# A change to a kernel

A Trainium2 kernel in raw Bass. Each change is traced through the code before it is run; then its result is given, and at the end why.

## The inputs

From the reference program:

~~~python
D_MODEL = 1024
BATCH = 1
SEQ = 256
DEPTH = 2
PLE_DIM = 256
N_MIXERS = 2
D_FF = 2816
FFN_HALF = 0.5
MLA_HEADS = 16
MLA_Q_RANK = 512
MLA_KV_RANK = 256
MLA_NOPE = 64
MLA_ROPE = 32
MLA_V = 64
ROPE_THETA = 10000.0
FOX_HEADS = 16
FOX_HEAD_DIM = 64
Q_BLOCK = 128
EPS = 1e-6
N_MLA_LAYERS = (DEPTH + N_MIXERS - 1) // N_MIXERS
N_FOX_LAYERS = DEPTH // N_MIXERS
DEPTH_2 = 1
BRANCH_W = D_MODEL // 2
POOL_WINDOWS = (2, 4, 8, 16)
N_POOL_GROUPS = len(POOL_WINDOWS)
POOL_GROUP_W = BRANCH_W // N_POOL_GROUPS
DILATED_GROUPS = ((128, 1), (512, 4), (2048, 16))
N_ATT_GROUPS = len(DILATED_GROUPS)
HEAD_DIM = 64
HEADS_PER_GROUP = BRANCH_W // HEAD_DIM
N_ATT_HEADS = N_ATT_GROUPS * HEADS_PER_GROUP
QKV_W = N_ATT_HEADS * HEAD_DIM
NUM_BUCKETS = 32
MAX_DISTANCE = 1024
IN_W = 2 * BRANCH_W + 3 * QKV_W + BRANCH_W + 2 * D_MODEL
RMS_EPS = 1e-6
NEG_INF = -1e30
_drawn_inputs = setup_inputs
def setup_inputs(seed=0):
    out = dict(first_inputs(seed))
    for name, value in second_inputs(seed + 1).items():
        if name != "x":
            out[name + "_2"] = value
    return out
def setup_inputs(seed=0):
    import zlib
    import numpy as np
    out = dict(_drawn_inputs(seed))
    spreads = {}
    factors = {'mla_g_q_lat': 3.292,
     'mla_g_qn': 3.404,
     'mla_g_kn': 3.43,
     'fox_g_qn': 3.068,
     'fox_g_kn': 2.706,
     'norm_gain_2': 3.971,
     'b_gate_2': 28.701,
     'rel_bias_2': 4.641,
     'pool_scale_2': 3.137}
    for name, (base, spread) in spreads.items():
        noise = np.random.default_rng([zlib.crc32(name.encode()), seed]).standard_normal(out[name].shape)
        drawn = base * np.exp(spread * noise) if base else spread * noise
        out[name] = __import__('jax').numpy.asarray(drawn.astype(out[name].dtype))
    for name, factor in factors.items():
        out[name] = (out[name] * factor).astype(out[name].dtype)
    return out
~~~

## The kernel

This version passes the check below. Parts that the changes do not touch are left out, as marked.

~~~python
from contextlib import ExitStack
import numpy as np
import concourse.bass as bass
from concourse import mybir
F32 = mybir.dt.float32
F32R = mybir.dt.float32r
BF16 = mybir.dt.bfloat16
I32 = mybir.dt.int32
ALU = mybir.AluOpType
ACT = mybir.ActivationFunctionType
AX = mybir.AxisListType.X
P = 128
S = 256
NT = S // P
D = 1024
DK = D // P
FF = 2816
FCH = FF // 256
PLE = 256
H = 16
QR, KVR, ROPE, NOPE = 512, 256, 32, 64
DQ = NOPE + ROPE
LAT = QR + KVR + ROPE
HD = 64
G3, H8 = 3, 8
NH2 = G3 * H8
EPS = 1e-6
RING = 4
GC = 2048
NEG = -1.0e30
DILATED = ((128, 1), (512, 4), (2048, 16))
POOL_WINDOWS = (2, 4, 8, 16)
G_LAYER, G_QLAT, G_KVLAT, G_NORM2, G_POOL = 32, 64, 68, 70, 78
NORM_GAIN = [0, 8, 16, 24, 32, 40, 48, 56, G_NORM2]
B2_CHUNKS = [("a_in", 0), ("q", 0), ("k", 0), ("v", 0), ("q", 1), ("k", 1), ("v", 1), ("q", 2), ("k", 2),
             ("v", 2), ("a_gate", 0), ("b_gp", 0), ("g", 0), ("g", 1), ("g", 2), ("g", 3)]
B2_COL = {"a_in": 0, "a_gate": 512, "q": 1024, "k": 2560, "v": 4096, "b_gp": 5632, "g": 6144}
B2_FILL = [0, 1, 2, 3, 4, 5, 6, 7, 8, 9, 10, 12, 14, 16, 17, 19]
B2_POOL, B2_MIX, B2_YAT, B2_YBT, B2_PA, B2_PB, B2_OUT = 11, 13, 15, 18, 20, 22, 24
B2_QKV = [(1, 2, 3), (4, 5, 6), (7, 8, 9)]
# ... lines 41 to 47 stand in the diff
NRUN = 7 + 2
TAB = NRUN * 128
def plan():
    sizes = {
        "norm": (0, 0, (1, 1, 1, 1), (4, 4, 4, 4)),
        "ffn": (33, 13, (0, 0, 0, 0), (0, 0, 0, 0)),
        "mla": (14, 12 + H, (H // 2 + 2, H // 2 + 2, H + 2, H), (H + 2, H + 2, H + 2, H)),
        "fox": (17, 9, (H, H, H, H // 2 + 3), (H, H, H, H // 2 + 3)),
        "ple": (5, 4, (0, 0, 0, 0), (0, 0, 0, 0)),
        "b2": (40, 26, tuple([n + 2 * (b == 3) for b, n in enumerate(U_FILLS)]),
               tuple([n + 2 * (b == 3) for b, n in enumerate(U_FILLS)])),
    }
    order = [("n0", "norm"), ("f0", "ffn"), ("n1", "norm"), ("mla", "mla"), ("n2", "norm"),
             ("f1", "ffn"), ("n3", "norm"), ("p0", "ple"), ("n4", "norm"), ("f2", "ffn"), ("n5", "norm"),
             ("fox", "fox"), ("n6", "norm"), ("f3", "ffn"), ("n7", "norm"), ("p1", "ple"), ("n8", "norm"),
             ("b2", "b2")]
    g = q = 0
    f, r = [0] * 4, [0] * 4
    at = {}
    for name, kind in order:
        at[name] = (g, q, tuple(f), tuple(r))
        dg, dq, df, dr = sizes[kind]
        g, q = g + dg, q + dq
        f = [a + b for a, b in zip(f, df)]
        r = [a + b for a, b in zip(r, dr)]
    return at, g
PLAN, NGROUPS = plan()
QUAD = 32
BATCHES = ((0, 3), (3, 6), (6, 9), (9, 11))
BATCH_PART = {3: (0, 0, 5), 4: (0, 5, 10), 5: (0, 10, 16), 6: (1, 0, 5), 7: (1, 5, 10), 8: (1, 10, 16),
              9: (2, 0, 5), 10: (2, 5, 10), 11: (2, 10, 16), 12: (3, 0, 4), 13: (3, 4, 8), 14: (3, 8, 12), 15: (3, 12, 16)}
EARLY_A = 2
def heads_at():
    before = {"mla": (1, 1, 1, 0), "fox": (0, 0, 0, 3), "b2": (0, 0, 0, 2)}
    return {n: tuple([a + b for a, b in zip(PLAN[n][x], before[n])] for x in (2, 3)) for n in before}
HEADS = heads_at()
S_FILL = 10
OT_READS = tuple(HEADS["mla"][1][b] + H for b in range(4))
OT_FILLS = tuple(HEADS["mla"][0][b] + (H // 2, H // 2, H, H)[b] for b in range(4))
SHARE_FILLS = (2, 2, 1, 1)
B2_END = tuple(HEADS["b2"][1][b] + U_FILLS[b] + SHARE_FILLS[b] for b in range(4))
PAIRS = H // 2
# ... lines 90 to 100 left out
def build(nc, I, out):
    with ExitStack() as ctx:
        def sem(name):
            return ctx.enter_context(nc.semaphore(name))
# ... lines 105 to 218 left out
        pr2 = x("pr2", [P, 2, 512])
        pT2 = x("pT2", [P, 2, 512])
        win = x("win", [P, 2, 1024])
        prow = pr2[0:1, 0, 0:S]
# ... lines 223 to 246 left out
        M = ctx.enter_context(nc.psum_tensor("misc", [P, 4, 512], F32))
# ... lines 248 to 263 left out
        raw_in = [sem(f"raw_in{i}") for i in range(RING)]
        piece_in = [sem(f"piece_in{i}") for i in range(DK + 2)]
        piece_hi = sem("piece_hi")
        piece_lo = sem("piece_lo")
        warm_set = sem("warm_set")
        hi_done = sem("hi_done")
        lo_done = sem("lo_done")
        w_used = sem("w_used")
        acc_ready = sem("acc_ready")
        acc_read = [sem(f"acc_read{i}") for i in range(2)]
        m_ready = [sem(f"m_ready{i}") for i in range(4)]
        m_read = [sem(f"m_read{i}") for i in range(4)]
        proj_ready = sem("proj_ready")
        h_added = sem("h_added")
        sq_done = sem("sq_done")
        rstd_done = sem("rstd_done")
        xh_done = sem("xh_done")
        silu_done = sem("silu_done")
        turned_done = sem("turned_done")
        ah_done = sem("ah_done")
        al_done = sem("al_done")
        gate_done = sem("gate_done")
        lat_sq = sem("lat_sq")
        lat_rstd = sem("lat_rstd")
        lh_done = sem("lh_done")
        kv_ready = sem("kv_ready")
        h_half = sem("h_half")
        out_half = sem("out_half")
        sq_half = sem("sq_half")
        early_y = sem("early_y")
        hi_half = sem("hi_half")
        lo_half = sem("lo_half")
        heads_sq = sem("heads_sq")
        heads_ss = sem("heads_ss")
        heads_rstd = sem("heads_rstd")
        heads_ready = sem("heads_ready")
        q_rotated = sem("q_rotated")
        max_done = sem("max_done")
        exp_done = sem("exp_done")
        rin_done = sem("rin_done")
        forget_exp = sem("forget_exp")
        forget_in = sem("forget_in")
# ... lines 306 to 311 stand in the diff
        angles = sem("angles")
        sines = sem("sines")
        v_step = sem("v_step")
        p_step = sem("p_step")
        win_in = [sem(f"win_in{i}") for i in range(2)]
        bg_in = sem("bg_in")
        h_out = sem("h_out")
        hp_in = sem("hp_in")
        b2_small = sem("b2_small")
        combine_in = sem("combine_in")
        combine_exp = sem("combine_exp")
        shares = sem("shares")
        share_wide = sem("share_wide")
        yb_done = sem("yb_done")
        mg_done = sem("mg_done")
        fg_in = sem("fg_in")
        y_done = sem("y_done")
        y_out = sem("y_out")
        def acc_reads(q):
            return 2 * (q // 2) + 2
        def tile_ready(eng, q, t, g, i=0, di=0):
            if t == 0 or g is None:
                eng.wait_ge(acc_ready, q + 1 + di * i)
            else:
                eng.wait_ge(w_used, g + 1 + 2 * di * i)
        def columns(g):
            gm, gx = PLAN["mla"][0], PLAN["fox"][0]
            if g in (gm, gm + 1):
                return 4 * (LAT - QR)
            if g - gm in MLA_Q:
                return 4 * 4 * DQ
            return DK * H if g == gx + 2 else GC
        def forget_weights(g):
            return wh[:, g % RING, 0:2 * DK * H].rearrange("p (k u n) -> p k u n", k=DK, u=2)
        block = ctx.enter_context(nc.Block())
        def by_position(a):
            return out[0].rearrange("(j a) n -> a j n", a=RES)[a]
        def copy_kv(eng, fill, t, n):
            src = acc(fill, t).rearrange("p (h d) -> p h d", d=NOPE + HD)
            dk = kn[:, t, :].rearrange("p (h d) -> p h d", d=DQ)[:, 4 * n:4 * n + 4, 0:NOPE]
            dv = vn[:, t, 4 * n * HD:4 * (n + 1) * HD].rearrange("p (h d) -> p h d", d=HD)
            for dst, part in ((dk, src[:, :, 0:NOPE]), (dv, src[:, :, NOPE:])):
                if eng is nc.scalar:
                    c = nc.scalar.activation(dst, part, ACT.Copy, scale=lrs[:, 1, t:t + 1])
                else:
                    c = nc.vector.tensor_scalar(dst, part, lrs[:, 1, t:t + 1], None, ALU.mult)
            c.then_inc(acc_read[fill % 2], 1)
        @block.sync
        def _(sp):
# ... lines 361 to 365 left out
            def fetch(g, parts, i=0):
                room(g, i)
                for dst, src in parts:
                    sp.dma_start(dst, src).then_inc(raw_in[g % RING], 16)
            def tall(g, w, row, col, n=512):
                dst = raw[:, g % RING, 0:4 * n].rearrange("p (k n) -> p k n", k=4)
                src = w[row:row + 512, col:col + n].rearrange("(k p) n -> p k n", p=P)
                fetch(g, [(dst[:, 2 * j:2 * j + 2, :], src[:, 2 * j:2 * j + 2, :]) for j in range(2)])
            def wide(g, w, row, col=0):
                dst = raw[:, g % RING, :].rearrange("p (k n) -> p k n", k=2)
                src = w[row:row + 256, col:col + D].rearrange("(k p) n -> p k n", p=P)
                fetch(g, [(dst[:, j:j + 1, :], src[:, j:j + 1, :]) for j in range(2)])
            def gate_up(g, w, k, c, i=0):
                dst = raw[:, g % RING, :].rearrange("p (k u n) -> p k u n", k=4, u=2)
                fetch(g, [(dst[:, :, j, :], w[512 * k:512 * k + 512, bass.ds(c * 256 + j * FF, 256)]
# ... lines 381 to 429 left out
            for n, c in enumerate(FOX_CHUNKS):
                for k in range(2):
                    tall(g + fox_group(n) + k, I["fox_w_in"][0], 512 * k, 512 * c)
                if n == 0:
                    dst = raw[:, (g + 2) % RING, 0:DK * H].rearrange("p (k n) -> p k n", k=DK)
                    src = I["fox_w_in"][0][:, 3 * D:3 * D + H].rearrange("(k p) n -> p k n", p=P)
                    fetch(g + 2, [(dst[:, 4 * j:4 * j + 4, :], src[:, 4 * j:4 * j + 4, :]) for j in range(2)])
# ... lines 437 to 440 left out
            g = PLAN["b2"][0]
# ... lines 442 to 453 left out
        def rows_ready(eng, r, t):
# ... lines 455 to 459 left out
            else:
                q = {1: PLAN["f0"][1] + 12, 2: PLAN["mla"][1] + 11 + H, 3: PLAN["f1"][1] + 12,
                     5: PLAN["f2"][1] + 12, 6: PLAN["fox"][1] + 8, 7: PLAN["f3"][1] + 12,
                     9: PLAN["b2"][1] + B2_OUT + 1}[r]
# ... lines 464 to 481 left out
        OH = {"mla": 0, "fox": 2, "b2": 2 + PAIRS}
        @block.tensor
        def _(pe):
# ... lines 485 to 496 left out
            def open_m(b, reads):
                if reads:
                    pe.wait_ge(m_read[b], reads)
            def products(dst, hi, lo, rhs_h, rhs_l, first, last):
                pe.matmul(dst, hi, rhs_h, start=first, stop=False)
                pe.matmul(dst, hi, rhs_l, start=False, stop=False)
                return pe.matmul(dst, lo, rhs_h, start=False, stop=last)
# ... lines 504 to 564 left out
            def turn(b, cols, src, rows=P, m=ident):
                return pe.transpose(M[0:rows, b, cols], src, m[:, :])
            def turn_rows(name, t, rows=h, opened=None):
                rd = opened or PLAN[name][3]
                for b in (2 * t, 2 * t + 1):
                    open_m(b, rd[b])
                for k in range(DK):
                    o = (k // 2) * P
                    mm = turn(2 * t + k % 2, slice(o, o + P), rows[:, t, k * P:(k + 1) * P])
# ... lines 574 to 583 left out
            def turn_half(name, t, n):
                b = 2 * t + n
                open_m(b, PLAN[name][3][b])
                for k in range(4 * n, 4 * n + 4):
                    o = (k % 4) * P
                    mm = turn(b, slice(o, o + P), h[:, t, k * P:(k + 1) * P])
# ... lines 590 to 615 left out
            def opening():
                def turn_quarter(n):
                    pe.wait_ge(x_in[n], 16)
                    for t in range(NT):
                        if n >= 2:
                            pe.wait_ge(m_read[2 * t + n % 2], 2)
                        for k in (2 * n, 2 * n + 1):
                            b, i = place(0, k, t)
                            mm = turn(b, slice(i * P, (i + 1) * P), h[:, t, k * P:(k + 1) * P])
# ... lines 625 to 679 left out
            def heads(ready):
                base = HEADS["mla"][1]
                sq = PLAN["mla"][1] + S_FILL
                def turned(i):
                    ready(i)
                    tb, tn = i % 2, i // 2
                    open_m(tb, base[tb] + 2 * tn)
                    for t in range(NT):
                        turn(tb, slice(t * P, (t + 1) * P), qn[:, t, i * DQ:(i + 1) * DQ], DQ)
                    for t in range(NT):
                        mm = turn(tb, slice(S + t * P, S + (t + 1) * P), kn[:, t, i * DQ:(i + 1) * DQ], DQ)
# ... lines 691 to 705 left out
                def probabilities(j):
                    pe.wait_ge(acc_read[(sq + j) % 2], acc_reads(sq + j))
                    open_m(2, base[2] + j)
                    for n in range(3):
                        mm = turn(2, slice(n * P, (n + 1) * P), probs[:, j % 2, n * P:(n + 1) * P])
                    mm.then_inc(m_ready[2], 1)
                def values(j):
                    pe.wait_ge(m_read[2], base[2] + j + 1)
                    open_m(3, base[3] + j)
# ... lines 715 to 761 left out
            def turn_first(k):
                pe.wait_ge(m_read[3], HEADS["mla"][1][3] + 2 * k + 2)
# ... lines 764 to 767 left out
            def first_products(k, part):
# ... lines 769 to 772 left out
                for n in range(2):
                    s, w = o_slot(k, n)
                    dst = acc(q + 10 + H + n, 0)
                    if part == 0:
# ... lines 777 to 779 left out
                        pe.matmul(dst, hi, wh[:, s, w], start=k == 0, stop=False)
                    if part == n:
                        pe.matmul(dst, hi, wl[:, s, w], start=False, stop=False)
# ... lines 783 to 793 left out
            def turn_behind(b, blocks):
                k = blocks[-1][1]
                pe.wait_ge(m_read[3], HEADS["mla"][1][3] + 2 * k + 2)
                open_m(b, OT_READS[b])
                for n, (t, k) in enumerate(blocks):
                    mm = turn(b, slice(n * P, n * P + P), hn[:, t, k * P:(k + 1) * P])
# ... lines 800 to 831 left out
            def turn_latents(ks, fill):
                pe.wait_ge(acc_read[fill % 2], acc_reads(fill))
                for k in ks:
                    if k % 2 == 0:
                        open_m(k // 2, r[k // 2])
                    for t in range(NT):
                        o = (k % 2) * S + t * P
                        mm = turn(k // 2, slice(o, o + P), lat[:, t, k * P:(k + 1) * P])
# ... lines 840 to 939 left out
            hr = HEADS["fox"][1]
            def even(i):
                if i < PAIRS:
# ... lines 943 to 945 left out
                    for b, src in enumerate((qf, kf)):
                        open_m(b, hr[b] + 2 * i)
                        for t in range(NT):
                            mm = turn(b, slice(t * P, (t + 1) * P), src[:, t, i * P:(i + 1) * P])
                        mm.then_inc(m_ready[b], 1)
                j = i - 2
                if 0 <= j < PAIRS:
# ... lines 953 to 955 left out
                    pe.wait_ge(m_read[2], hr[2] + 2 * j + 1)
                    pe.wait_ge(m_read[3], hr[3] + j + 1)
# ... lines 958 to 967 left out
            def odd(i, between=None):
                if i < PAIRS:
                    for b in range(2):
                        pe.wait_ge(m_read[b], hr[b] + 2 * i + 1)
# ... lines 972 to 984 left out
                if 0 <= j < PAIRS:
                    for lane in (1, 0):
                        pe.wait_ge(lane_ready[lane], j + 1)
                        open_m(2 + lane, hr[2 + lane] + (2 - lane) * j)
                        for n in range(3):
                            mm = turn(2 + lane, slice(n * P, (n + 1) * P), prf[:, j % 2, lane, n * P:(n + 1) * P])
# ... lines 991 to 1006 left out
            for n in range(1, 6):
                fill = q + fox_fill(n)
                open_acc(fill)
                for k in range(2):
                    w = fox_group(n) + k
                    wait_group(g + w)
                    for half in range(2):
# ... lines 1014 to 1024 left out
                        if (w, half) == (3, 0):
                            pe.wait_ge(acc_read[(q + 1) % 2], acc_reads(q + 1))
                            open_m(3, r[3])
# ... lines 1028 to 1031 left out
                        if (w, half) == (4, 1):
                            pe.wait_ge(forget_in, 2)
                            open_m(3, r[3] + 1)
# ... lines 1035 to 1038 left out
                        if (w, half) == (5, 0):
                            open_m(3, r[3] + 2)
                            turn(3, slice(0, P), fl[:, 0, :, :].rearrange("p t h -> p (t h)"), NT * H)\
                                .then_inc(m_ready[3], 1)
            def o_rows(j, t, halves=(0, 1)):
                s = (g + 13 + j // 2) % RING
                if t == 0:
                    wait_group(g + 13 + j // 2)
                    pe.wait_ge(m_read[2], hr[2] + 2 * j + 2)
                for n in halves:
                    if j == 0:
                        open_tile(q + 7 + n, t)
                    w = slice((j % 2) * D + n * 512, (j % 2) * D + (n + 1) * 512)
                    mm = products(acc(q + 7 + n, t), oh[:, j, t * P:(t + 1) * P], ol[:, j, t * P:(t + 1) * P],
                                  wh[:, s, w], wl[:, s, w], j == 0, j == DK - 1)
                    if j == DK - 1 and t == 0:
                        mm.then_inc(acc_ready, 1)
                if t == NT - 1 and j % 2:
                    mm.then_inc(w_used, 1)
            o_rows(0, 0, (0,))
            odd(FOX_REST // 2, lambda: o_rows(0, 0, (1,)))
            for n in range(FOX_REST + 1, 2 * PAIRS + 3):
                (odd if n % 2 else even)(n // 2)
                o_rows((n - FOX_REST) // 2, (n - FOX_REST) % 2)
            o_rows(6, 0)
            o_rows(7, 0)
            o_rows(6, 1)
            turn_h("n6", 6)()
            o_rows(7, 1)
            ffn("f3", "n6", 6, "n7", 7)
            ple("p1", "n7", 7, "n8", 8)
            g, q, f, r = PLAN["b2"]
            hr = HEADS["b2"][1]
            def qkv_of(n, grp, t, head, w):
                return qkv[:, grp % 2, n, t, head * HD:head * HD + w]
            def even(i):
                if i < NU:
                    grp, n = UNITS[i]
                    for c in B2_QKV[grp][0:2]:
                        fill = q + B2_FILL[c]
                        pe.wait_ge(acc_read[fill % 2], acc_reads(fill))
                    heads_ = [2 * n] if grp == 0 else [4 * n, 4 * n + 2]
                    for b in range(2):
                        open_m(b, r[b] + 2 * i)
                        for m, head in enumerate(heads_):
                            for t in range(NT):
                                o = (2 * m + t) * P
                                mm = turn(b, slice(o, o + P), qkv_of(b, grp, t, head, P))
# ... lines 1087 to 1098 stand in the diff
                        pe.wait_ge(m_read[b], r[b] + 2 * i + 1)
                    grp = UNITS[i][0]
                    n, w = (2, S) if grp == 0 else (4, P)
                    for m in range(n):
                        for lane in range(2):
                            rows = slice(HD * lane, HD * lane + HD)
                            kc = slice(0, S) if grp == 0 else slice(m * P, m * P + P)
                            mm = pe.matmul(M[:, lane, m * w:m * w + w], qT2[rows, m * P:m * P + P], kT2[rows, kc],
                                           start=True, stop=True)
                            if m == n - 1:
                                mm.then_inc(m_ready[lane], 1)
# ... lines 1110 to 1117 stand in the diff
                        for kt in range(NT):
                            for lane in range(2):
                                rows = slice(HD * lane, HD * lane + HD)
                                mm = pe.matmul(M[rows, 2, 0:S], qkv_of(2, grp, kt, 2 * n + lane, HD),
                                               pT2[:, lane, :].rearrange("p (t k q) -> p t k q", t=NT, k=NT)[:, :, kt, :],
                                               start=kt == 0, stop=kt == 1)
                    else:
                        for pair_ in range(2):
                            for t in range(NT):
                                o = (2 * pair_ + t) * P
                                for lane in range(2):
                                    rows = slice(HD * lane, HD * lane + HD)
                                    mm = pe.matmul(M[rows, 2, o:o + P], qkv_of(2, grp, t, 4 * n + 2 * pair_ + lane, HD),
                                                   pT2[:, lane, o:o + P], start=True, stop=True)
                    mm.then_inc(m_ready[2], 1)
            def attend(w):
                i = (w - U_FIRST) // 2
                if 0 <= i <= NU:
                    (odd if (w - U_FIRST) % 2 else even)(i)
            def turn_shares(j):
                pe.wait_ge(share_wide, j + 1)
                for b in (2 * (j % 2), 2 * (j % 2) + 1):
                    open_m(b, hr[b] + U_FILLS[b] + j // 2)
                    for k in range(2):
                        for t in range(NT):
                            o, c = k * S + t * P, (2 * (b % 2) + k) * P
                            mm = turn(b, slice(o, o + P), wide[j][:, t, c:c + P])
                    mm.then_inc(m_ready[b], 1)
            def turn_fill(fill, rows):
                open_acc(fill)
                for k in range(4):
                    for t in range(NT):
                        o = (k % 2) * S + t * P
                        mm = pe.transpose(acc(fill, k // 2)[:, o:o + P], rows[:, t, k * P:(k + 1) * P], ident[:, :])
                mm.then_inc(acc_ready, 1)
            for c in range(len(B2_CHUNKS)):
                open_acc(q + B2_FILL[c])
                if c == 0:
                    pe.wait_ge(h_half, 2)
                    turn_half("n8", 1, 0)
                    rows_ready(pe, 8, 0)
                    turn_half("n8", 0, 1)
                for k in range(2):
# ... lines 1161 to 1165 left out
                    if w == 1:
                        pe.wait_ge(rstd_done, NT * 9)
                        open_m(3, r[3])
                        by_rest = ident[:, :].rearrange("p (j a) -> p a j", a=RES)
                        for n in range(NT):
                            dst = M[0:1, 3, n * P:(n + 1) * P].rearrange("p (a t j) -> p a t j", a=2, t=NT)
                            for t in range(NT):
                                mm = pe.matmul(dst[:, :, t, :], rstd[:, t:t + 1], by_rest[:, 2 * n:2 * n + 2, :],
                                               start=True, stop=True)
                        mm.then_inc(m_ready[3], 1)
                    if w == 2:
                        open_m(3, r[3] + 1)
# ... lines 1178 to 1231 left out
            def turn_merged(t):
                pe.wait_ge(mg_done, t + 1)
                turn_rows("b2", t, mg, B2_END)
# ... lines 1235 to 1251 left out
        def _(act):
# ... lines 1253 to 1447 left out
            def heads():
                f, _ = HEADS["mla"]
# ... lines 1450 to 1535 left out
            hf, hr = HEADS["fox"]
            def even(i):
                if i < PAIRS:
                    act.wait_ge(m_ready[0], hf[0] + 2 * i + 1)
# ... lines 1540 to 1547 left out
                if 0 <= i - 2 < PAIRS:
                    j = i - 2
                    act.wait_ge(m_ready[2], hf[2] + 2 * j + 2)
                    act.activation(oh[:, j, :], M[:, 2, 0:S], ACT.Copy).then_inc(oh_done, 1)
            def odd(i):
                j = i - 1
                if 0 <= j < PAIRS:
                    act.wait_ge(m_ready[3], hf[3] + j + 1)
                    act.activation(pTf[:, 1, :], M[:, 3, 0:3 * P], ACT.Copy).then_inc(m_read[3], 1)
                if i < PAIRS:
                    for lane in range(2):
                        act.wait_ge(m_read[lane], hr[lane] + 2 * i + 2)
# ... lines 1560 to 1605 left out
            g, q, f, r = PLAN["b2"]
            hf = HEADS["b2"][0]
            def even(i):
                if i < NU:
                    n = 256 if UNITS[i][0] == 0 else 512
                    act.wait_ge(m_ready[0], hf[0] + 2 * i + 1)
                    act.activation(qT2[:, 0:n], M[:, 0, 0:n], ACT.Copy, scale=HD ** -0.5).then_inc(m_read[0], 1)
                if i:
                    act.wait_ge(m_ready[3], hf[3] + i)
                    act.activation(pT2[:, 1, :], M[:, 3, :], ACT.Copy).then_inc(m_read[3], 1)
            def odd(i):
                if i < NU:
                    grp, n = UNITS[i]
                    for lane in range(2):
                        act.wait_ge(max_done, H + 2 * i + lane + 1)
                        for m in range(2 if grp == 0 else 4):
# ... lines 1622 to 1626 left out
                            e = act.activation(pr2[:, lane, cols], pr2[:, lane, cols], ACT.Exp,
                                               bias=nmx[:, t, j:j + 1], accum_out=rs[:, t, j:j + 1])
                        e.then_inc(exp_done, 1)
            def attend(w):
                i = (w - U_FIRST) // 2
                if 0 <= i <= NU:
                    (odd if (w - U_FIRST) % 2 else even)(i)
            def scaledp(t):
                act.wait_ge(m_read[3], HEADS["b2"][1][3])
# ... lines 1636 to 1690 left out
            for b in range(4):
                if b == 2:
                    split_to(g + 40)
                act.wait_ge(m_ready[b], hf[b] + U_FILLS[b] + SHARE_FILLS[b] + 1)
# ... lines 1695 to 1708 left out
        def _(dve):
# ... lines 1710 to 1849 left out
            def ffn(name, r, after):
# ... lines 1851 to 1860 left out
                def turned_blocks(n):
# ... lines 1862 to 1865 left out
                    for m in range(first, last):
                        i, o = m % 4, m // 4
                        src = a_n[QUAD * i:QUAD * i + QUAD, batch % 2, :, 0:256 * (b - a)]
                        dst = aT[QUAD * o:QUAD * o + QUAD, 2 * a:2 * b, :]
                        e = dve.transpose(dst.rearrange("p c (t i r) -> p t c i r", t=NT, i=4)[:, :, :, i, :],
                                          src.rearrange("p t (c o r) -> p t c o r", o=4, r=QUAD)[:, :, :, o, :])
# ... lines 1872 to 1992 left out
            def heads():
                f, r = HEADS["mla"]
# ... lines 1995 to 2146 left out
            hf, hr = HEADS["fox"]
# ... lines 2148 to 2172 left out
            def even(i):
                if i < PAIRS:
                    dve.wait_ge(m_ready[1], hf[1] + 2 * i + 1)
# ... lines 2176 to 2191 left out
            def odd(i):
                if i < PAIRS:
                    if i >= 2:
                        dve.wait_ge(m_ready[3], hf[3] + i - 1)
                    if i == 0:
                        dve.wait_ge(decay_in, 16 * NT)
                    for lane in range(2):
                        head = 2 * i + lane
                        dve.wait_ge(m_ready[lane], hf[lane] + 2 * i + 2)
# ... lines 2201 to 2209 left out
                if 0 <= j < PAIRS:
                    dve.wait_ge(m_ready[2], hf[2] + 2 * j + 1)
# ... lines 2212 to 2223 left out
            for t in range(NT):
                e = dve.scalar_tensor_tensor(fl[:, 0, t, :], M[:, 3, 2 * t * H:(2 * t + 1) * H], scaled(5, t), bf[:, :],
                                             ALU.mult, ALU.add)
            link(e)
            for t in range(NT):
                e = dve.scalar_tensor_tensor(fl[:, 0, t, :], M[:, 3, (2 * t + 1) * H:2 * (t + 1) * H], rstd[:, t:t + 1],
                                             fl[:, 0, t, :], ALU.mult, ALU.add)
            e.then_inc(m_read[3], 1)
            for n in range(1, 6):
                m = n - n // 3
                for k in range(2):
                    w = fox_group(n) + k
                    attend((w, 0))
                    split_to(g + w + 3)
                    if w == 3:
                        dve.wait_ge(forget_exp, 3)
                        for t in range(NT):
                            dve.scalar_tensor_tensor(fl[:, 2, t, :], fl[:, 0, t, :], 0.0, fl[:, 1, t, :],
                                                     ALU.min, ALU.subtract).then_inc(forget_in, 1)
                    if w == 4:
                        dve.wait_ge(m_ready[3], f[3] + 2)
                        dve.tensor_copy(fl[:, 0, :, :], M[:, 3, 0:2 * H].rearrange("p (t h) -> p t h", t=NT))\
                           .then_inc(m_read[3], 1)
                    if w == 5:
                        dve.wait_ge(m_ready[3], f[3] + 3)
                        dve.tensor_copy(crows[:, :], M[0:NT * H, 3, 0:P]).then_inc(m_read[3], 1)
                    attend((w, 1))
                if n % 3 < 2:
                    sum_heads(m)
                    split_to(g + w + 4)
                    scale_heads(m)
            for n in range(FOX_REST, 2 * PAIRS + 4):
                (odd if n % 2 else even)(n // 2)
            matrix_out(g + 13, q + 7, 6, "n6")
            ffn("f3", 6, "n7")
            ple("p1", "n7", 7, "n8")
            g, q, _, _ = PLAN["b2"]
            hf, hr = HEADS["b2"]
            def even(i):
                if i < NU:
                    n = 256 if UNITS[i][0] == 0 else 512
# ... lines 2265 to 2272 stand in the diff
                    for lane in range(2):
                        dve.wait_ge(m_ready[lane], hf[lane] + 2 * i + 2)
                        if lane == 0:
                            dve.wait_ge(win_in[i % 2], WIN_IN[i])
                        sc, pv = M[:, lane, :], pr2[:, lane, :]
                        if grp == 0:
                            wv = win[:, i % 2, 512 * lane:512 * lane + 512]
                            by = "p (t k) -> p t k"
                            nv = nmx[:, :, 2 * n + lane]
                            e = dve.tensor_tensor(pv, sc, wv, ALU.add)
                            pv = pv.rearrange(by, t=NT)
                        else:
                            wv = win[:, i % 2, 256 * lane:256 * lane + 256].rearrange("p (m k) -> p m k", m=2)
                            by = "p (m t k) -> p m t k"
                            pv, sc = (v.rearrange(by, m=2, t=NT) for v in (pv, sc))
                            j = H8 * grp + 4 * n + lane
                            nv = nmx[:, :, j:j + 3:2].rearrange("p t m -> p m t")
                            e = dve.tensor_tensor(pv, sc, wv.unsqueeze(2).to_broadcast([P, 2, NT, P]), ALU.add)
                        e.then_inc(m_read[lane], 1)
                        dve.wait_ge(m_read[lane], hr[lane] + 2 * i + 2)
# ... lines 2293 to 2299 stand in the diff
            def attend(w):
                i = (w - U_FIRST) // 2
                if 0 <= i <= NU:
                    (odd if (w - U_FIRST) % 2 else even)(i)
            def scaledp(t):
                return rstdp[:, t:t + 1]
            def combine():
                groups = lambda ap: ap.rearrange("p t (g h) -> p t g h", g=G3)
                nm, sm = groups(nmx[:, :, :]), groups(rs[:, :, :])
                low = cmb[:, 0, 0:NT * H8].rearrange("p (t h) -> p t h", t=NT)
# ... lines 2310 to 2316 stand in the diff
                    e = dve.tensor_tensor(c_in[:, :, j, :], low, nm[:, :, j, :], ALU.subtract)
                e.then_inc(combine_in, 1)
                dve.wait_ge(combine_exp, 1)
                link(dve.tensor_tensor(c_in, c_e, sm, ALU.mult))
                link(dve.tensor_tensor(den, c_in[:, :, 0, :], c_in[:, :, 1, :], ALU.add))
                link(dve.tensor_tensor(den, den, c_in[:, :, 2, :], ALU.add))
                link(dve.reciprocal(den, den))
                for j in range(G3):
                    e = dve.tensor_tensor(c_in[:, :, j, :], c_e[:, :, j, :], den, ALU.mult)
                e.then_inc(shares, 1)
            def share(j):
                for b in range(2):
                    m = 2 * (j % 2) + b
                    dve.wait_ge(m_ready[m], hf[m] + U_FILLS[m] + j // 2 + 1)
                    o, to = oraw[:, j, 2 * b:2 * b + 2, :], yt[:, 2 * b:2 * b + 2, :]
                    e = dve.tensor_tensor(o if j else to, pair(M[:, m, :]), o, ALU.mult)
                    if j:
                        link(e)
                        p = 2 * (1 - j % 2) + b
                        dve.wait_ge(m_read[p], hr[p] + U_FILLS[p] + 1)
                        e = dve.tensor_tensor(to, to, o, ALU.add)
                    e.then_inc(m_read[m], 1)
            def gate_outputs():
                pf = q + B2_YBT
                dve.wait_ge(acc_ready, pf + 1)
                for b in range(2):
                    dve.wait_ge(m_read[b], B2_END[b])
                    y = yt[:, 2 * b:2 * b + 2, :]
                    dve.tensor_tensor(y, pair(acc(pf, b)), y, ALU.mult).then_inc(acc_read[pf % 2], 1)
                for b in range(2):
                    dve.wait_ge(oh_done, OH["b2"] + 4 + b + 1)
                    dve.tensor_tensor(ybl[:, 2 * b:2 * b + 2, :], yt[:, 2 * b:2 * b + 2, :],
                                      ybh[:, 2 * b:2 * b + 2, :].bitcast(F32), ALU.subtract).then_inc(yb_done, 1)
            for c, (what, j) in enumerate(B2_CHUNKS):
                fill = q + B2_FILL[c]
                for k in range(2):
                    w = 2 * c + k
                    split_to(g + w + 3)
                    if w == 1:
                        dve.wait_ge(m_ready[3], hf[3] - 1)
                        dve.tensor_copy(prow, M[0:1, 3, 0:S]).then_inc(m_read[3], 1)
                    if w == 2:
                        dve.wait_ge(m_ready[3], hf[3])
                        dve.tensor_copy(rstdp[:, :], M[:, 3, 0:NT]).then_inc(m_read[3], 1)
                        dve.wait_ge(m_read[3], hr[3])
# ... lines 2362 to 2392 left out
                if c == 12:
                    pf = q + B2_YAT
                    for k in range(4):
                        if k % 2 == 0:
                            dve.wait_ge(oh_done, OH["b2"] + k + 2)
# ... lines 2398 to 2412 left out
            for t in range(NT):
# ... lines 2414 to 2424 left out
                for b in (2 * t, 2 * t + 1):
                    dve.wait_ge(oh_done, OH["b2"] + 6 + b + 1)
# ... lines 2427 to 2449 left out
        def _(pool):
# ... lines 2451 to 2455 left out
            def inverse_rms(dst, src, n, width, signal):
                link(pool.tensor_scalar(dst, src, 1.0 / width, EPS, ALU.mult, ALU.add))
                pool.tensor_tensor(dst, dst, mhalf[:, 0:n], ALU.pow).then_inc(signal, 1)
# ... lines 2459 to 2513 left out
            for c in range(4):
# ... lines 2515 to 2520 left out
                if c == 1:
                    pool.wait_ge(m_read[3], HEADS["fox"][1][3])
# ... lines 2523 to 2530 left out
            for r in range(6, 9):
                norm(r)
            q = PLAN["b2"][1]
            hr = HEADS["b2"][1]
            pool.dma_start(bass.AP(h_d, 0, [[D, P], [P * D, NT], [1, D]]), h[:, :, :]).then_inc(h_out, 16)
            for t in range(NT):
                for b in range(2):
                    pool.wait_ge(m_ready[2 * t + b], PLAN["n8"][2][2 * t + b] + 1)
            pool.wait_ge(h_out, 16)
            for n in range(2):
                pool.dma_start(h[RUN * n:RUN * n + RUN, :, :],
                               bass.AP(h_d, n * D, [[RES * D, RUN], [2 * D, NT], [1, D]])).then_inc(hp_in, 16)
            pool.dma_start(bands[:, :, :, :], I["c_bands"]).then_inc(b2_small, 16)
            pool.dma_start(wp[:, :, :], I["w_pool_2"][0].rearrange("g c d -> c g d")).then_inc(b2_small, 16)
            pool.wait_ge(table_wide, 16 * NRUN)
            for i, (grp, n) in enumerate(UNITS):
                if i >= 2:
                    for b in range(2):
                        pool.wait_ge(m_read[b], hr[b] + 2 * (i - 2) + 2)
                wv = win[:, i % 2, :]
                if grp == 0:
                    for lane in range(2):
                        for al in range(2):
                            for t in range(NT):
                                o = 512 * lane + S * t
                                src = RUN * 128 * (NRUN * (2 * n + lane) + 3 - al - 2 * t) + RUN - 1
                                pool.dma_start(wv[RUN * al:RUN * al + RUN, o:o + S]
                                               .rearrange("p (a j) -> p a j", a=RES),
                                               bass.AP(scratch, src, [[127, RUN], [RUN * 128, RES], [1, RUN]]))\
                                    .then_inc(win_in[i % 2], 16)
                else:
                    if i < 6:
                        link(pool.memset(wv[:, 0:512], NEG))
                    for lane in range(2):
                        for al in range(2):
                            src = RUN * 128 * (NRUN * (4 * n + lane) + 6 + grp) + RUN - 1
                            pool.dma_start(wv[RUN * al:RUN * al + RUN, 0:512]
                                           .rearrange("p (l m k) -> p l m k", l=2, m=2)
                                           [:, lane, :, RUN * al:RUN * al + RUN],
                                           bass.AP(scratch, src, [[127, RUN], [2 * RUN * TAB, 2], [1, RUN]]))\
                                .then_inc(win_in[i % 2], 16)
            for b in range(2):
# ... lines 2573 to 2579 stand in the diff
            pool.wait_ge(sq_half, 1)
            link(pool.tensor_scalar(ssqh[:, 0:1], ssqh[:, 0:1], 1.0 / D, EPS, ALU.mult, ALU.add))
            pool.wait_ge(sq_done, NT * 9 + 2)
            link(pool.tensor_scalar(rstd[:, 1:2], ssqh[:, 1:2], 1.0 / D, ssqh[:, 0:1], ALU.mult, ALU.add))
            pool.tensor_tensor(rstd[:, 1:2], rstd[:, 1:2], mhalf[:, 0:1], ALU.pow).then_inc(rstd_done, 1)
def constants():
    i = np.arange(P)
    mats = np.zeros((3, P, P), np.float32)
    mats[0] = np.eye(P)
    mats[1] = i[:, None] <= i[None, :]
    mats[2] = np.where(i[None, :] > i[:, None], np.float32(NEG), np.float32(0))
    bucket = np.zeros(TAB, np.int64)
    for c in range(TAB):
        run, m = c // 128, c % 128
        window, dil = DILATED[max(run - 6, 0)]
        off = RES * (m - RUN + 1) + (run - 3 if run < 7 else 0)
        n = abs(off)
        if off % dil or n > window // 2:
            bucket[c] = 32
            continue
        large = 8 + int(np.float32(np.log(np.float32(max(n, 1)) / np.float32(8)) / np.float32(np.log(128.0)) * 8))
        bucket[c] = (16 if off > 0 else 0) + (n if n < 8 else min(large, 15))
    at = np.arange(S) % RES * RUN + np.arange(S) // RES
    bands = np.zeros((P, NT, 4, S), np.float32)
    for g, w in enumerate(POOL_WINDOWS):
        for t in range(S):
            lo, hi = max(t - w // 2, 0), min(t + w // 2 - 1, S - 1)
            for s in range(lo, hi + 1):
                bands[at[s] % P, at[s] // P, g, at[t]] += np.float32(1) / np.float32(hi - lo + 1)
            bands[at[t] % P, at[t] // P, g, at[t]] -= 1
    freq = (np.float32(10000.0) ** (-np.arange(0, ROPE, 2, dtype=np.float32) / ROPE)).astype(np.float32)
    return bucket, {"c_mats": mats, "c_bands": bands, "c_freq": freq}
_AS_IS = ["x", "ffn1_w_in", "ffn1_w_out", "ffn2_w_in", "ffn2_w_out", "ple_w_proj", "ple_w_gate", "mla_w_in",
          "mla_w_uq", "mla_w_ukv", "mla_w_o", "fox_w_in", "fox_b_f", "fox_w_o", "w_in_2", "b_gate_2",
          "w_pool_2", "w_proj_a_2", "w_proj_b_2", "w_out_2", "final_gain_2"]
_OUTS = [((1, S, D), "float32")]
def kernel(**inputs):
    import concourse.bacc as _bacc
    from concourse.bass_utils import run_bass_kernel_spmd as _run
    def per_feature(v):
        return np.asarray(v).reshape(-1, P).T
    arrays = {n: np.ascontiguousarray(inputs[n]) for n in _AS_IS}
# ... lines 2622 to 2637 left out
    feed, I = {}, {}
    for name, a in arrays.items():
        feed[f"in_{name}_dram"] = a
        I[name] = nc.dram_tensor(f"in_{name}_dram", a.shape, mybir.dt.from_np(a.dtype), kind="ExternalInput").ap()
# ... lines 2642 to 2645 left out
~~~

## The check

Each version is built for the chip and then run in the instruction-level simulator with its race detector on. The run must end, and the outputs must be finite and agree with the reference within bounds. A version can fail by a data race, a semaphore race, a deadlock, NaN or inf, wrong values, a read of memory that it has not written, or a refusal by the build. The simulator fills memory that was never written with NaN and refuses most reads of bytes that still belong to an earlier tile. The race detector takes semaphore waits and drains, with what follows from them, as order. Queue order serves between TensorE's matmuls and transposes, except in the row-tile case below; on another engine it does not order a compute instruction's write after an earlier compute instruction's read, whatever the distance. It also counts as data races, when nothing orders them, two engines on one PSUM bank and 32-partition quadrant, reads included; two matmuls from different row tiles of one tiling mode into one bank and quadrant; and two Pool instructions in which different Q7 cores both read or both write the same 16 partitions, the cores being counted from each operand's start partition. A wait on an engine's compute instruction covers its earlier compute instructions. Most reads of SBUF or PSUM bytes last written under another tensor's name are refused, padding included.

## Change 1, to the kernel above

~~~diff
--- before.py
+++ after.py
@@ -41,7 +41,7 @@
 RES, RUN = 4, 64
 UNITS = [(0, n) for n in range(4)] + [(1, n) for n in range(2)] + [(2, n) for n in range(2)]
 NU = len(UNITS)
-U_FILLS = (2 * NU, 2 * NU, 2 * NU, NU)
+U_FILLS = (2 * NU, 2 * NU, NU, NU)
 U_FIRST = 6
 WIN_IN = [16 * sum(8 if UNITS[j][0] == 0 else 4 for j in range(i % 2, i + 1, 2)) for i in range(NU)]
 B2_COMBINE = U_FIRST + 2 * NU + 2
@@ -306,6 +306,7 @@
         decay_out = sem("decay_out")
         decay_in = sem("decay_in")
         fox_exp = sem("fox_exp")
+        p_turned = sem("p_turned")
         lane_ready = [sem(f"lane_ready{i}") for i in range(2)]
         pl_done = sem("pl_done")
         table_wide = sem("table_wide")
@@ -1087,12 +1088,11 @@
                         mm.then_inc(m_ready[b], 1)
                 if i:
                     j = i - 1
-                    for lane in range(2):
-                        pe.wait_ge(exp_done, 2 * j + lane + 1)
-                        open_m(2 + lane, hr[2 + lane] + (2 - lane) * j)
-                        for m in range(4):
-                            mm = turn(2 + lane, slice(m * P, m * P + P), pr2[:, lane, m * P:m * P + P])
-                        mm.then_inc(m_ready[2 + lane], 1)
+                    pe.wait_ge(exp_done, 2 * j + 2)
+                    open_m(3, hr[3] + j)
+                    for m in range(4):
+                        mm = turn(3, slice(m * P, m * P + P), pr2[:, 1, m * P:m * P + P])
+                    mm.then_inc(m_ready[3], 1)
             def odd(i):
                 if i < NU:
                     for b in range(2):
@@ -1110,8 +1110,9 @@
                 if i:
                     j = i - 1
                     grp, n = UNITS[j]
-                    pe.wait_ge(m_read[2], hr[2] + 2 * j + 1)
+                    pe.wait_ge(p_turned, j + 1)
                     pe.wait_ge(m_read[3], hr[3] + j + 1)
+                    open_m(2, hr[2] + j)
                     fill = q + B2_FILL[B2_QKV[grp][2]]
                     pe.wait_ge(acc_read[fill % 2], acc_reads(fill))
                     if grp == 0:
@@ -2265,8 +2266,13 @@
                     dve.wait_ge(m_ready[1], hf[1] + 2 * i + 1)
                     dve.tensor_copy(kT2[:, 0:n], M[:, 1, 0:n]).then_inc(m_read[1], 1)
                 if i:
-                    dve.wait_ge(m_ready[2], hf[2] + 2 * i - 1)
-                    dve.tensor_copy(pT2[:, 0, :], M[:, 2, :]).then_inc(m_read[2], 1)
+                    dve.wait_ge(exp_done, 2 * i - 1)
+                    for m in range(16):
+                        a, o = m % 4, m // 4
+                        src = pr2[QUAD * a:QUAD * a + QUAD, 0, :].rearrange("p (m o r) -> p m o r", m=4, o=4)
+                        dst = pT2[QUAD * o:QUAD * o + QUAD, 0, :].rearrange("p (m a r) -> p m a r", m=4, a=4)
+                        e = dve.transpose(dst[:, :, a, :], src[:, :, o, :])
+                    e.then_inc(p_turned, 1)
             def odd(i):
                 if i < NU:
                     grp, n = UNITS[i]
@@ -2293,7 +2299,7 @@
                         dve.tensor_reduce(nv, pv, AX, ALU.max, negate=True).then_inc(max_done, 1)
                 if i:
                     grp, n = UNITS[i - 1]
-                    dve.wait_ge(m_ready[2], hf[2] + 2 * i)
+                    dve.wait_ge(m_ready[2], hf[2] + i)
                     w = 1 if grp == 0 else 2
                     dve.tensor_copy(oraw[:, grp, w * n:w * n + w, :],
                                     M[:, 2, 0:w * S].rearrange("p (k n) -> p k n", k=w)).then_inc(m_read[2], 1)
@@ -2310,7 +2316,7 @@
                 den = cmb[:, 3, 0:NT * H8].rearrange("p (t h) -> p t h", t=NT)
                 c_in, c_e = (cmb[:, n, :].rearrange("p (t g h) -> p t g h", t=NT, g=G3) for n in (1, 2))
                 dve.wait_ge(exp_done, 2 * NU)
-                dve.wait_ge(m_read[2], hr[2] + 2 * NU)
+                dve.wait_ge(m_read[2], hr[2] + NU)
                 link(dve.tensor_tensor(low, nm[:, :, 0, :], nm[:, :, 1, :], ALU.min))
                 link(dve.tensor_tensor(low, low, nm[:, :, 2, :], ALU.min))
                 for j in range(G3):
@@ -2573,7 +2579,7 @@
                 pool.wait_ge(m_read[b], hr[b] + 2 * NU)
             pool.dma_start(bg[:, :, :], bass.AP(I["b_gate_2"].tensor, 0, [[0, P], [512, 4], [1, 512]]))\
                 .then_inc(bg_in, 16)
-            pool.wait_ge(m_ready[2], HEADS["b2"][0][2] + 2 * NU)
+            pool.wait_ge(m_ready[2], HEADS["b2"][0][2] + NU)
             pool.dma_start(fg[:, :], bass.AP(I["final_gain_2"].tensor, 0, [[0, P], [1, D]])).then_inc(fg_in, 16)
             pool.wait_ge(sq_done, NT * 9 + 1)
             inverse_rms(rstd[:, 0:1], ssq[:, 0:1], 1, D, rstd_done)
~~~

### Trace

1. The diff, hunk by hunk.
- H1: `U_FILLS[2]` goes from 16 to 8 (NU = 8); it feeds `plan()`, `B2_END`, `turn_shares`, `share` and the final ScalarE wait.
- H2: new semaphore `p_turned`.
- H3: TensorE `even` drops the lane 0 turn into bank 2, with its `exp_done` wait, `open_m(2, ...)` and `m_ready[2]` increment; lane 1 into bank 3 stays.
- H4: TensorE `odd` waits on `p_turned >= j + 1` and `open_m(2, hr[2] + j)`.
- H5: VectorE `even` replaces the copy out of bank 2 with 16 `dve.transpose` from `pr2[:, 0]` to `pT2[:, 0]`.
- H6: VectorE `odd` waits on `m_ready[2] >= hf[2] + i`.
- H7: `combine` waits on `m_read[2] >= hr[2] + NU`.
- H8: Pool waits on `m_ready[2] >= ... + NU`.

2. Bank 2 counts. Does any constant still expect 16? `m_ready[2]` now rises once per unit, in TensorE `odd(j + 1)`, to `hf[2] + j + 1`. VectorE `odd(i)` asks for `hf[2] + i`: 1 at i = 1, 4 at i = 4, 8 at i = 8. Its `oraw` copy raises `m_read[2]` to `hr[2] + i`. `open_m(2, hr[2] + j)` at j = 0 asks for the base, at j = 7 for the copy of unit 6. H7 and H8 ask for 8, the last value. `turn_shares`, `share` and `B2_END` use `U_FILLS[b]` by name, and b2 is last in `order`. All printed counts agree.

3. Values of the transpose. With `src[32a + p, m, o, r]` = `pr2[32a + p, 0, 128m + 32o + r]` and `dst[32o + r, m, a, p]` = `pT2[32o + r, 0, 128m + 32a + p]`, each 32×32 block is turned in place of its mirror. Trip m = 6 has a = 2, o = 1: partitions 64..95, columns 128m' + 32..63, go to partitions 32..63, columns 128m' + 64..95. The 16 trips cover all 128 × 512 elements, which equals four 128×128 transposes. The Trainium skill, "VectorE: DVE Perf Modes", gives the VectorE transpose as SBUF to SBUF in 32×32 blocks; both operands are SBUF, 32 partitions, one input each. The dtype given by `x(...)` is left out.

4. Read of `pr2[:, 0]` after Exp. VectorE `even(i)` waits for `exp_done >= 2i - 1`. ScalarE raises it once per lane, so unit j = i − 1, lane 0, gives 2j + 1 = 2i − 1: 1, 7, 15 for i = 1, 4, 8. That wait orders the read after the Exp.

5. Next write of `pr2[:, 0]`. VectorE `odd(i)` writes it with `dve.tensor_tensor(pv, sc, wv, ALU.add)`, on the engine that just read it, so queue order does not serve. Is there a chain from the transposes? The waits ahead of the add are `m_ready[0] >= hf[0] + 2i + 2` and `win_in`.
- `m_ready[0]` comes from the score matmuls in TensorE `odd(i)`. They follow `pe.wait_ge(m_read[b], r[b] + 2i + 1)`. For b = 1 that increment is the `kT2` copy, which stands before the transposes in VectorE `even(i)`, so it does not cover them. For b = 0 it is ScalarE's `qT2` copy.
- `pe.wait_ge(p_turned, j + 1)` stands in the `if i:` part of `odd(i)`, after the score matmuls. At the scores TensorE has seen only `p_turned >= i - 1`, the transposes of `even(i - 1)`.
- `win_in` follows Pool's wait on `m_read[b] >= hr[b] + 2(i - 2) + 2`, two units back.

For i = 1: the transposes read unit 0's probabilities and raise `p_turned` to 1; the add for unit 1 waits for `m_ready[0] >= hf[0] + 4`, raised before TensorE waits on `p_turned >= 1`. Between the two on VectorE lie `split_to(g + w + 3)` and left-out lines; `split_to` is not printed. Before the change the reader was TensorE's turn in `even(i)`, ahead of the scores in TensorE's queue, so `m_ready[0]` covered it. That cover went with H3. On the printed lines, the read of `pr2[:, 0]` in `even(i)` and the write in `odd(i)` are unordered for i = 1..7.

6. Write of `pT2[:, 0]` against TensorE's earlier read. The value matmuls of unit i − 2 read it in `odd(i - 1)`. VectorE `odd(i - 1)` waited on `m_ready[2] >= hf[2] + i - 1`, raised by the last of those matmuls, and matmuls complete in order. For i = 8 that is `hf[2] + 7`, unit 6. At i = 1 there is no earlier unit; VectorE `even(0)` waited on `m_ready[1]`, which covers earlier TensorE work. This pair is ordered.

7. Read of `pT2[:, 0]` by TensorE. `p_turned >= j + 1` is raised by the last transpose of `even(j + 1)` and covers the fifteen before it. All bytes are written under the name `pT2` first. Each value of `p_turned` has one possible increment.

8. The dropped wait `exp_done >= 2j + 1` on TensorE is implied by `exp_done >= 2j + 2`, still present. The dropped `open_m(2, ...)` returns in H4. ScalarE's in-place Exp of unit i on `pr2[:, 0]` follows `max_done`, raised after the add, so it depends on step 5's gap and adds nothing new. Lane 1 is still read by TensorE ahead of the scores that raise `m_ready[1]`.

9. Deadlock. VectorE `even(i)` needs ScalarE `odd(i - 1)`, which needs `max_done` from VectorE `odd(i - 1)`, earlier in the queue. TensorE `odd(i)` needs `p_turned` from VectorE `even(i)`, which needs only TensorE `even(i)` and that Exp. No cycle forms.

10. Weighing. Counts, layout, legality and the `pT2` orders close. The write-after-read on `pr2[:, 0]` between the VectorE transposes of `even(1)` and the add of `odd(1)` has no printed wait chain, and the detector goes by waits rather than timing, so it would be met on every schedule at the first unit boundary. Only a VectorE self-wait in unprinted code could cover it. The forecast is a data race.

Verdict before the run: it fails with a data race (chance of passing: 27 in 100).

### Result

The version failed with a data race.

~~~text
RaceCondition: Single-core race (core 0)
WRITE(pr2_138) without proper synchronization with prior op READ(pr2_138) which is DVE instruction #1153, but this WRITE is only synchronized with DVE instructions through #1152.
Prior Instruction I-10322 : DVE StreamTranspose wait:S[exp_done]>=1 out=[dt.float32@pT2_139_set:[[1024, 32], [128, 4], [1, 32]]] in=[dt.float32@pr2_138_set:[[1024, 32], [128, 4], [1, 32]]] 
Current Instruction I-10342 : DVE TensorTensor wait:S[win_in1]>=128 out=[dt.float32@pr2_138_set:[[1024, 128], [1, 512]]] in=[dt.float32@misc_set:[[2048, 128], [1, 512]], dt.float32@win_140_set+1024:[[2048, 128], [1, 512]]] op=AluOpType.add  update:S[m_read0]++1
~~~

## Trying a fix

Step 5 found it: I-10322, the first transpose of `even(1)`, DVE #1153 with `exp_done` >= 1, reads `pr2`; I-10342, the lane 0 add after `win_in1` >= 128, writes it while ordered only through #1152. A wait on `p_turned` ahead of that add is missing.

~~~diff
--- before.py
+++ after.py
@@ -2280,4 +2280,6 @@
                         dve.wait_ge(m_ready[lane], hf[lane] + 2 * i + 2)
                         if lane == 0:
+                            if i:
+                                dve.wait_ge(p_turned, i)
                             dve.wait_ge(win_in[i % 2], WIN_IN[i])
                         sc, pv = M[:, lane, :], pr2[:, lane, :]
~~~

`p_turned` reaches i on the last transpose of `even(i)`, so the wait orders all sixteen reads before the add and the later Exp. That increment stands earlier in VectorE's queue and does not depend on `odd(i)`, so no cycle forms, and later increments follow the wait. TensorE's use of `p_turned` is unchanged. The remaining risk is a stale bank 2 count or another reader order in left-out lines, which the first race may have hidden. Chance of passing: 84 in 100.

The patched version passed the check.

The run confirms that `dve.wait_ge(p_turned, i)` closes the race, and that the bank 2 counts and left-out lines which the forecast held open hide no second fault in this check; the patched version was not run on a chip. It cures the fault: the missing order is now in the program. All of change 1 stays. It gives up only the freedom of the lane 0 add to start before the last transpose ends.

## Why change 1 failed

The deciding rule comes from the check: off TensorE, queue order does not order a compute instruction's write after an earlier compute instruction's read, whatever the distance. The add also stands in the kernel before the change. There TensorE's turn read `pr2[:, 0]` ahead of the scores in its queue, so the add's wait on `m_ready[0]` covered that read.

Harm on a chip is not settled (not run). The Trainium skill, "VectorE: DVE Perf Modes", measures stale same-engine reads after writes, not this direction. Its model, which has no vendor document behind it, holds an instruction whose start quadrant changes. The last transpose is on quadrant 3 and the add starts on quadrant 0, so the chip is likely spared.

The trace in hindsight. Step 5 decided it: it followed each wait of the add to its source. One side remark is off: step 8 says that ScalarE's Exp depends on step 5's gap, but its wait on `max_done`, raised later in VectorE's queue, covers the transposes by itself; its finding that nothing new is added stands. Steps 5 and 10 rested on left-out lines, `split_to` among them; the message settles that none of them covers the transposes, and confirms i = 1 as the first meeting. Step 10 is too narrow in saying that only a VectorE self-wait could have covered it: a chain through another engine that had waited on a later VectorE increment, or a drain, would have served too. It also gives the dtype that step 3 left open: float32. Step 6 at i = 1 leaned partly on unprinted earlier use of `pT2`; the patched version keeps those lines and clears the check. The trace named no second fault, and the run of the patched version showed none.

To carry over. When a read moves from TensorE to the engine that next overwrites the buffer, check that this write waits, directly or through a chain, on an increment of the last new read or of a later compute instruction on its engine, or that a drain stands between the two. An increment from an instruction just before the read does not cover it.
